# A change to a kernel

A Trainium2 kernel in raw Bass. Each change is traced through the code before it is run; then its result is given, and at the end why.

## The inputs

From the reference program:

~~~python
D_MODEL = 1024
BATCH = 1
SEQ = 1024
DEPTH = 1
EPS = 1e-6
D_CONV = D_MODEL // 2
CONV_K = 3
HEAD_DIM = 64
N_HEADS = (D_MODEL // 2) // HEAD_DIM
N_KV_HEADS = 2
GQA_GROUP = N_HEADS // N_KV_HEADS
D_ATTN = N_HEADS * HEAD_DIM
D_KV = N_KV_HEADS * HEAD_DIM
WINDOW = 128
BLK = 128
D_MIX = D_CONV + D_ATTN
D_IN_PROJ = 3 * D_CONV + D_ATTN + 2 * D_KV
N_EXPERTS = 64
TOP_K = 8
N_GROUPS = 8
TOPK_GROUPS = 4
D_EXPERT = D_MODEL // 4
ROUTED_SCALE = 2.5
MOE_BLK = 128
kernel_name = "hymba_conv_swa_sink_alibi_moe_block"
_drawn_inputs = setup_inputs
def setup_inputs(seed: int = 0) -> dict:
    key = jax.random.key(seed)
    ks = jax.random.split(key, 20)
    f32 = jnp.float32
    nrm = lambda k, shape, scale: jax.random.normal(k, shape, f32) * scale
    gain = lambda k, shape: 1.0 + 0.02 * jax.random.normal(k, shape, f32)
    L = DEPTH
    return {
        "x": jax.random.normal(ks[0], (BATCH, SEQ, D_MODEL), f32),
        "mix_norm_w": gain(ks[1], (L, D_MODEL)),
        "w_in": nrm(ks[2], (L, D_MODEL, D_IN_PROJ), D_MODEL ** -0.5),
        "conv_w": nrm(ks[3], (L, CONV_K, D_CONV), CONV_K ** -0.5),
        "q_norm_w": gain(ks[4], (L, HEAD_DIM)),
        "k_norm_w": gain(ks[5], (L, HEAD_DIM)),
        "sinks": nrm(ks[6], (L, N_HEADS), 0.5),
        "conv_out_norm_w": gain(ks[7], (L, D_CONV)),
        "attn_out_norm_w": gain(ks[8], (L, D_ATTN)),
        "w_out": nrm(ks[9], (L, D_MIX, D_MODEL), D_MIX ** -0.5),
        "ffn_norm_w": gain(ks[10], (L, D_MODEL)),
        "w_router": nrm(ks[11], (L, D_MODEL, N_EXPERTS), D_MODEL ** -0.5),
        "router_bias": nrm(ks[12], (L, N_EXPERTS), 0.01),
        "w_exp_gate": nrm(ks[13], (L, N_EXPERTS, D_MODEL, D_EXPERT), D_MODEL ** -0.5),
        "w_exp_up": nrm(ks[14], (L, N_EXPERTS, D_MODEL, D_EXPERT), D_MODEL ** -0.5),
        "w_exp_down": nrm(ks[15], (L, N_EXPERTS, D_EXPERT, D_MODEL), D_EXPERT ** -0.5),
        "w_sh_gate": nrm(ks[16], (L, D_MODEL, D_EXPERT), D_MODEL ** -0.5),
        "w_sh_up": nrm(ks[17], (L, D_MODEL, D_EXPERT), D_MODEL ** -0.5),
        "w_sh_down": nrm(ks[18], (L, D_EXPERT, D_MODEL), D_EXPERT ** -0.5),
    }
def setup_inputs(seed=0):
    import zlib
    import numpy as np
    out = dict(_drawn_inputs(seed))
    spreads = {}
    factors = {}
    for name, (base, spread) in spreads.items():
        noise = np.random.default_rng([zlib.crc32(name.encode()), seed]).standard_normal(out[name].shape)
        drawn = base * np.exp(spread * noise) if base else spread * noise
        out[name] = __import__('jax').numpy.asarray(drawn.astype(out[name].dtype))
    for name, factor in factors.items():
        out[name] = (out[name] * factor).astype(out[name].dtype)
    return out
~~~

## The kernel

This version passes the check below. Parts that the changes do not touch are left out, as marked.

~~~python
from contextlib import ExitStack
import concourse.bass as bass
from concourse import mybir
F32 = mybir.dt.float32
BF16 = mybir.dt.bfloat16
I32 = mybir.dt.int32
ALU = mybir.AluOpType
ACT = mybir.ActivationFunctionType
AX = mybir.AxisListType
P = 128
EPS = 1e-6
BIG = 1e30
SCALE_ROUTED = 2.5
class Tile:
    def __init__(self, t, par, half):
        self.t, self.par, self.half = t, par, half
    def next(self):
        return Tile(self.t + 1, 1 - self.par, self.half + self.par)
    def prev(self):
        return Tile(self.t - 1, 1 - self.par, self.half - (1 - self.par))
def hymba_moe(nc, x, mix_norm_w, w_in, conv_w, q_norm_w, k_norm_w, sinks, conv_out_norm_w, attn_out_norm_w,
              w_out, ffn_norm_w, w_router, router_bias, w_exp_gate, w_exp_up, w_exp_down, w_sh_gate, w_sh_up,
              w_sh_down, out):
    S, D = x.shape[1], x.shape[2]
    DC = conv_w.shape[2]
    HD = q_norm_w.shape[1]
    NH = sinks.shape[1]
    DA = NH * HD
    DIN = w_in.shape[2]
    DKV = (DIN - 3 * DC - DA) // 2
    NKV = DKV // HD
    HP = NH // NKV
    NE = w_router.shape[2]
    FE = w_exp_gate.shape[3]
    NG, TOPG, TOPK = 8, 4, 8
    EG = NE // NG
    NT = S // P
    KT = D // P
    FT = FE // P
    assert NT == 8 and KT == 8 and NKV == 2 and DC == DA == 512 and FT == 2
    HB = P // 2
    JMAX = S * TOPK // P + NE // 2
    JT = JMAX + 6
    MIN_JOBS = S * TOPK // P
    NSLOT = 4
    NSH = NT
    SLOTW = 3 * KT * FE
    x2, out2 = x[0], out[0]
    mixw_d, convw_d = mix_norm_w[0], conv_w[0]
    with ExitStack() as ctx:
        def sb(name, shape, dt=F32):
            return ctx.enter_context(nc.sbuf_tensor(name, shape, dt))
        def sem(name):
            return ctx.enter_context(nc.semaphore(name))
        u_dram = nc.dram_tensor("u_dram", [S + 2, DC], F32).ap()
        xn_dram = nc.dram_tensor("xn_dram", [S, D], F32).ap()
        x1_dram = nc.dram_tensor("x1_dram", [S, D], F32).ap()
        table = nc.dram_tensor("slot_table", [NE * S, 2], F32).ap()
        psP = ctx.enter_context(nc.psum_tensor("psP", [P, 2, 512], F32))
        psT = ctx.enter_context(nc.psum_tensor("psT", [P, 8, 128], F32))
        psW = ctx.enter_context(nc.psum_tensor("psW", [P, 4, 512], F32))
        WIN = KT * DIN
        wts = sb("wts", [P, WIN + KT * D])
        w_in_sb = wts[:, 0:WIN].rearrange("p (k n) -> p k n", k=KT)
        w_out_sb = wts[:, WIN:WIN + KT * D].rearrange("p (k n) -> p k n", k=KT)
        assert WIN == 3 * SLOTW and KT * D >= SLOTW
        ident = sb("ident", [P, P])
        minus_half = sb("minus_half", [P, 16])
# ... lines 69 to 85 left out
        AREA = 14 * 1024
        area = sb("area", [P, AREA])
        at = [0]
        def cut(words):
            at[0] += words
            assert at[0] <= AREA
            return area[:, at[0] - words:at[0]]
        x_sb = cut(2 * D).rearrange("p (b n) -> p b n", b=2)
        s_sb = cut(NH * 2 * P).rearrange("p (h k) -> p h k", h=NH)
# ... lines 95 to 152 left out
        sg, hh = kv_sb[:, 0, :], kv_sb[:, 1, :]
        hT = cut(FE).rearrange("p (f n) -> p f n", f=FT)
        base = cut(2 * NE)
        tab_i = cut(JT).bitcast(I32)
        tab_w = cut(JT)
        GUW = KT * FE
        up1 = at[0] - gu1_at
        assert up1 >= GUW
        gu1 = area[:, gu1_at:gu1_at + 2 * up1].rearrange("p (m n) -> p m n", m=2)[:, :, 0:GUW]
        cut(GUW - (at[0] - gu1_at - up1))
        gu0 = cut(2 * GUW).rearrange("p (m n) -> p m n", m=2)
        gu_b = [gu0.rearrange("p m (k f) -> p m k f", k=KT), gu1.rearrange("p m (k f) -> p m k f", k=KT)]
        tabB_i = cut(JT)[0:HB, :].bitcast(I32)
        dn_b = wts[:, NSLOT * SLOTW:NSLOT * SLOTW + FT * D]
        cnt_i = sb("cnt_i", [NE, 2], I32)
        nb_row = sb("nb_row", [NE, P], BF16)
# ... lines 169 to 207 left out
        s_soft = sem("soft")
        s_exps = sem("exps")
        s_pT_ready = sem("pT_ready")
        s_o_norm = sem("o_norm")
        s_y_sq = sem("y_sq")
        s_y_rms = sem("y_rms")
        s_y_scaled = sem("y_scaled")
        s_yT_ready = sem("yT_ready")
        s_u_ready = sem("u_ready")
        s_conv = sem("conv")
        s_x1_ready = sem("x1_ready")
        s_x1_sq = sem("x1_sq")
        s_xn_ready = sem("xn_ready")
        s_xnT_ready = sem("xnT_ready")
        s_sigm = sem("sigm")
        s_route = sem("route")
        s_pos_ready = sem("pos_ready")
        s_pre_pe = sem("pre_pe")
        s_post = sem("post")
        s_post_pe = sem("post_pe")
        s_n_jobs = sem("n_jobs_ready")
        s_slots = sem("slots")
        s_jobrow_pe = sem("jobrow_pe")
        s_jobrow = sem("jobrow_ready")
        s_tab_t = sem("tab_t")
        s_tab = sem("tab")
        s_sc_tab = sem("sc_tab")
        s_xg_t = sem("xg_t")
        s_gu = sem("gu")
        s_silu = sem("silu")
        s_h_ready = sem("h_ready")
        s_th = sem("th")
        s_hT_ready = sem("hT_ready")
        s_down = sem("down")
        s_y_ready = sem("y_ready")
        s_xT_ready = sem("xT_ready")
        s_idx_cp = sem("idx_cp")
        s_added = [sem("added_out"), sem("added_x1")]
        s_merged = sem("merged")
        s_jobs_ld = sem("jobs_ld")
        s_gu_copy = sem("gu_copy")
        s_dn_copy = sem("dn_copy")
        s_x_sq = sem("x_sq")
        x_ld = [sem(f"x_ld{b}") for b in range(2)]
        g_ld = [sem(f"g_ld{b}") for b in range(2)]
        r_ld = [sem(f"r_ld{b}") for b in range(2)]
        sh_st = [sem(f"sh_st{b}") for b in range(2)]
        win_ld = [sem(f"win_ld_{g}") for g in ("c", "h", "b", "q", "kv")]
        w_ld = [sem(f"w_ld{b}") for b in range(NSLOT)]
        carried = {e.engine: sem(f"carried_{n}") for n, e in
                   (("sp", nc.sync), ("pool", nc.gpsimd), ("dve", nc.vector))}
        N_CONST = 11
        GROUPS = [("c", DC, DC), ("h", 2 * DC, DC), ("b", 0, DC), ("q", 3 * DC, DA), ("kv", 3 * DC + DA, 2 * DKV)]
        NGR = len(GROUPS)
        N_RT = NG + 17
        N_SL = 5
        CD = 13
        J_TAB = 3
        def front(eng, step):
            step(Tile(0, 0, 0), True, False)
            with eng.Fori(0, (NT - 2) // 2) as i:
                step(Tile(2 * i + 1, 1, i), False, False)
                step(Tile(2 * i + 2, 0, i + 1), False, False)
            step(Tile(NT - 1, 1, NT // 2 - 1), False, True)
        def routed_jobs(eng, c, jobs):
            pairs = eng.value_load(n_jobs[0:1, 2 + c:3 + c], min_val=MIN_JOBS // 2 - c, max_val=JMAX // 2)
            full = eng.value_load(n_jobs[0:1, 4 + c:5 + c], min_val=MIN_JOBS // 4 - c, max_val=JMAX // 4)
            with eng.Fori(0, full) as i:
                jobs(i * 2, (0, 1))
                jobs(i * 2 + 1, (0, 1))
            two = eng.alloc_register(f"two_{c}")
            eng.reg_load(two, n_jobs[0:1, 6 + c:7 + c])
            with eng.If_ne(two, 0):
                jobs(full * 2, (0, 1))
            one = eng.alloc_register(f"one_{c}")
            eng.reg_load(one, n_jobs[0:1, 8 + c:9 + c])
            with eng.If_ne(one, 0):
                jobs(pairs, (0,))
            return one
        def carry(eng):
            eng.sem_inc(carried[eng.engine], 1)
        def bc(ap, shape):
            return ap.to_broadcast(shape)
        block = ctx.enter_context(nc.Block())
        @block.sync
        def _(sp):
            def load_x(T):
                sp.dma_start(x_sb[:, T.par], x2[bass.ds(T.t * P, P), :]).then_inc(x_ld[T.par], 16)
            load_x(Tile(0, 0, 0))
            for g, (_, c0, n) in enumerate(GROUPS):
                sp.dma_start(w_in_sb[:, :, c0:c0 + n], w_in[0].rearrange("(k p) n -> p k n", p=P)[:, :, c0:c0 + n]) \
                  .then_inc(win_ld[g], 16)
                if g == 2:
                    sp.wait_ge(s_const_pool, 15)
            load_x(Tile(1, 1, 0))
            sp.dma_start(w_out_sb, w_out[0].rearrange("(k p) n -> p k n", p=P)).then_inc(s_wout_ld, 16)
            sp.wait_ge(s_const_dve, 5)
            sp.dma_start(table.rearrange("(p q j) c -> p q (j c)", p=P, q=NE * S // (P * P)),
                         bc(tabT[:, 0:P, :].rearrange("p j c -> p (j c)").unsqueeze(1), [P, NE * S // (P * P), 2 * P])) \
              .then_inc(s_init_st, 16)
            sp.dma_start(u_dram[0:2, :], zrow[:, :]).then_inc(s_init_st, 16)
            sp.wait_ge(s_init_st, 32)
            def shift_u(T):
                sp.wait_ge(s_u_ready, T.t + 1)
                sp.dma_start(u_dram[bass.ds(T.t * P + 2, P), :], u_sb).then_inc(s_u_st, 16)
                sp.wait_ge(s_u_st, (T.t + 1) * 16)
                carry(sp)
                sp.wait_ge(s_conv, T.t * 6)
                sp.dma_start(u1, u_dram[bass.ds(T.t * P + 1, P), :]).then_inc(s_u_ld, 16)
                sp.dma_start(u2, u_dram[bass.ds(T.t * P, P), :]).then_inc(s_u_ld, 16)
            shift_u(Tile(0, 0, 0))
            shift_u(Tile(1, 1, 0))
            sp.wait_ge(s_x1_ready, 1)
            load_x(Tile(2, 0, 1))
            with sp.Fori(0, (NT - 2) // 2 - 1) as i:
                for T in (Tile(2 * i + 1, 1, i), Tile(2 * i + 2, 0, i + 1)):
                    shift_u(T.next())
                    sp.wait_ge(s_x1_ready, T.t + 1)
                    load_x(Tile(T.t + 2, T.par, T.half + 1))
            for T in (Tile(NT - 3, 1, NT // 2 - 2), Tile(NT - 2, 0, NT // 2 - 1)):
                shift_u(T.next())
                if T.t == NT - 3:
                    sp.wait_ge(s_x1_ready, T.t + 1)
                    load_x(Tile(NT - 1, 1, NT // 2 - 1))
            def load_w(slot, gate, up, down):
                w = wts[:, slot * SLOTW:(slot + 1) * SLOTW]
                n = KT * FE
                sp.dma_start(w[:, 0:n], gate.rearrange("(p k) f -> p (k f)", k=KT)).then_inc(w_ld[slot], 16)
                sp.dma_start(w[:, n:2 * n], up.rearrange("(p k) f -> p (k f)", k=KT)).then_inc(w_ld[slot], 16)
                sp.dma_start(w[:, 2 * n:3 * n], down.rearrange("(p k) f -> p (k f)", k=FT)).then_inc(w_ld[slot], 16)
            sp.wait_ge(s_proj, NT * NGR)
            load_w(0, w_sh_gate[0], w_sh_up[0], w_sh_down[0])
            load_w(1, w_exp_gate[0, 0], w_exp_up[0, 0], w_exp_down[0, 0])
            load_w(2, w_exp_gate[0, 1], w_exp_up[0, 1], w_exp_down[0, 1])
            def shared_rows(j, par):
                sp.dma_start(xg[:, par], xn_dram[bass.ds(j * P, P), :]).then_inc(r_ld[par], 16)
            sp.wait_ge(s_x1_ready, NT)
            sp.wait_ge(s_xn_st, 16 * (NT - 1))
            shared_rows(0, 0)
            shared_rows(1, 1)
            sp.wait_ge(s_xn_st, 16 * NT)
            sp.wait_ge(s_x1_st, 16 * NT)
            sp.wait_ge(s_pv, NT)
            load_w(3, w_exp_gate[0, 2], w_exp_up[0, 2], w_exp_down[0, 2])
            def shared_out(j, par):
                sp.wait_ge(s_y_ready, j + 1)
                sp.dma_start(out2[bass.ds(j * P, P), :], ysb[:, par]).then_inc(sh_st[par], 16)
            for j in range(NSH):
                if j + 2 < NSH:
                    sp.wait_ge(s_xg_t, j + 1)
                    shared_rows(j + 2, j % 2)
                if j >= 1:
                    shared_out(j - 1, (j - 1) % 2)
            def load_e(e, slot):
                load_w(slot, w_exp_gate[0, bass.ds(e, 1)].rearrange("a k f -> (a k) f"),
                       w_exp_up[0, bass.ds(e, 1)].rearrange("a k f -> (a k) f"),
                       w_exp_down[0, bass.ds(e, 1)].rearrange("a k f -> (a k) f"))
            sp.wait_ge(s_down, NSH)
            load_e(3, 0)
            shared_out(NSH - 1, (NSH - 1) % 2)
            sp.wait_ge(s_n_jobs, 4)
            with sp.Fori(0, (NE - NSLOT) // NSLOT) as i:
                for k in range(NSLOT):
                    e = i * NSLOT + NSLOT + k
                    ended_at = sp.value_load(jend_i[0:1, bass.ds(e - NSLOT, 1)], min_val=0, max_val=JMAX)
                    sp.wait_ge(s_down, ended_at + NSH)
                    load_e(e, (k + 1) % NSLOT)
            n = sp.value_load(n_jobs[0:1, 0:1], min_val=MIN_JOBS, max_val=JMAX)
            for b in range(2):
                sp.wait_ge(s_added[b], n * 16)
            sp.wait_ge(s_merged, 8 * S // P)
            carry(sp)
        @block.gpsimd
        def _(pool):
            def const(dst, src):
                pool.dma_start(dst, src, allow_slow_non_contiguous=True).then_inc(s_const_ld, 16)
            pool.dma_start(mixw[:, :], mix_norm_w[0].rearrange("(k p) -> p k", p=P),
                           allow_slow_non_contiguous=True).then_inc(s_mixw_ld, 16)
            nc.gpsimd.memset(minus_half[:, :], -0.5).then_inc(s_const_pool, 1)
            nc.gpsimd.memset(ident[:, :], 0.0).then_inc(s_const_pool, 1)
            pool.wait_ge(s_const_pool, 2)
            nc.gpsimd.affine_select(out=ident[:, :], in_=ident[:, :], compare_op=ALU.not_equal, fill=1.0, base=0,
                                    pattern=[[-1, P]], channel_multiplier=1).then_inc(s_const_pool, 1)
            def rsqrt(out_, in_, n, sem_, before):
                pool.wait_ge(sem_, before)
                nc.gpsimd.tensor_tensor(out_, in_, minus_half[:, 0:n], ALU.pow).then_inc(sem_, 1)
            def rsqrt_x(T):
                rsqrt(st_x[:, 2:3], st_x[:, 1:2], 1, s_x_rms, T.t * 2 + 1)
            rsqrt_x(Tile(0, 0, 0))
            const(outw[:, 0:KT // 2], conv_out_norm_w[0].rearrange("(k p) -> p k", p=P))
            const(outw[:, KT // 2:KT], attn_out_norm_w[0].rearrange("(k p) -> p k", p=P))
            for h in range(NKV):
                const(qw[h * HD:(h + 1) * HD, :], q_norm_w[0].rearrange("(p a) -> p a", a=1))
                const(kw[h * HD:(h + 1) * HD, :], k_norm_w[0].rearrange("(p a) -> p a", a=1))
            const(sink[:, :], sinks[0].partition_broadcast(P))
            const(convw[:, :, :].rearrange("p k n -> p (k n)"), conv_w[0].rearrange("k n -> (k n)").partition_broadcast(P))
            const(ffnw[:, :], ffn_norm_w[0].partition_broadcast(P))
            const(rbias[:, :], router_bias[0].partition_broadcast(P))
            const(wr[:, :, :].rearrange("p k n -> p (k n)"), w_router[0].rearrange("(p k) n -> p (k n)", k=KT))
            nc.gpsimd.memset(ones_bf[:, :], 1.0).then_inc(s_const_pool, 1)
            nc.gpsimd.memset(tri_bf[:, :], 1.0).then_inc(s_const_pool, 1)
            nc.gpsimd.memset(upper_bf[:, :], 1.0).then_inc(s_const_pool, 1)
            nc.gpsimd.memset(gtri[:, :, :], 1.0).then_inc(s_const_pool, 1)
            pool.wait_ge(s_const_pool, 7)
            nc.gpsimd.affine_select(out=tri_bf[:, :], in_=tri_bf[:, :], compare_op=ALU.is_gt, fill=0.0, base=0,
                                    pattern=[[1, P]], channel_multiplier=-1).then_inc(s_const_pool, 1)
            nc.gpsimd.affine_select(out=upper_bf[:, 0:NE], in_=upper_bf[:, 0:NE], compare_op=ALU.is_gt, fill=0.0,
                                    base=0, pattern=[[1, NE]], channel_multiplier=-1).then_inc(s_const_pool, 1)
            nc.gpsimd.affine_select(out=upper_bf[:, NE:2 * NE], in_=upper_bf[:, NE:2 * NE], compare_op=ALU.is_ge,
                                    fill=0.0, base=0, pattern=[[1, NE]], channel_multiplier=-1) \
                .then_inc(s_const_pool, 1)
            nc.gpsimd.affine_select(out=gtri[:, :, :], in_=gtri[:, :, :], compare_op=ALU.is_gt, fill=0.0, base=0,
                                    pattern=[[1, NG], [-1, NG]], channel_multiplier=0).then_inc(s_const_pool, 1)
            nc.gpsimd.iota(dist_i, pattern=[[-P, 2], [-1, P]], base=P, channel_multiplier=1) \
                .then_inc(s_const_pool, 1)
# ... lines 423 to 426 left out
            def store(T):
                pool.wait_ge(s_xn_ready, (T.t + 1) * 3)
                pool.dma_start(xn_dram[bass.ds(T.t * P, P), :], xn).then_inc(s_xn_st, 16)
                pool.dma_start(x1_dram[bass.ds(T.t * P, P), :], x1).then_inc(s_x1_st, 16)
            def rsqrt_qk(T):
                rsqrt(st_q[:, 2, :], st_q[:, 1, :], NH + NKV, s_qk_norm, T.t * 8 + 5)
            def rsqrt_y(T):
                rsqrt(st_y[:, 2, :], st_y[:, 1, :], 2, s_y_rms, T.t * 2 + 1)
            def rsqrt_xn(T):
                rsqrt(st_n[:, 2:3], st_n[:, 1:2], 1, s_xn_ready, T.t * 3 + 1)
            def scatter_slots(t):
                if t == 0:
                    pool.wait_ge(s_init_st, 32)
                pool.wait_ge(s_slots, N_SL * (t + 1))
                for j in range(8):
                    n = t * 8 + j
                    pool.indirect_dma_start(out=table[:, :],
                                            out_offset=bass.IndirectOffsetOnAxis(ap=slot_i[:, n:n + 1], axis=0),
                                            in_=pay[:, t, j, :], in_offset=None).then_inc(s_sc_tab, 16)
# ... lines 446 to 468 left out
            def gather(j, par, copies):
                pool.wait_ge(s_xg_t, j - 1)
                nc.gpsimd.tensor_copy(gidx[:, par:par + 1], tab_i[:, bass.ds(j - NSH, 1)]).then_inc(s_idx_cp, 1)
                pool.wait_ge(s_idx_cp, copies + 1)
                carry(pool)
                pool.indirect_dma_start(out=xg[:, par], out_offset=None, in_=xn_dram[:, :],
                                        in_offset=bass.IndirectOffsetOnAxis(ap=gidx[:, par:par + 1], axis=0),
                                        bounds_check=S - 1, oob_is_err=False).then_inc(g_ld[par], 16)
# ... lines 477 to 499 left out
            def jobs(i, ks):
                for k in ks:
                    j = i * 2 + (NSH + k)
                    gather(j + 4, k, i * 6 + (4 + 3 * k))
                    scatter(j, k, i * 6 + (5 + 3 * k))
# ... lines 505 to 517 left out
        def _(pe):
            def mm(out_, lhsT, rhs, start, stop):
                return nc.tensor.matmul(out_, lhsT, rhs, start=start, stop=stop)
            def t_x(T):
                pe.wait_ge(s_x_scaled, T.t + 1)
                for k in range(KT):
                    i = nc.tensor.transpose(psT[:, k, :], xs[:, k * P:(k + 1) * P], ident[:, :])
                i.then_inc(s_tx, 1)
# ... lines 526 to 535 left out
            def t_qk(T):
                pe.wait_ge(s_qk_norm, (T.t + 1) * 8)
                for hp in range(HP):
                    nc.tensor.transpose(psT[:, hp, :], qn[:, hp * P:(hp + 1) * P], ident[:, :])
                nc.tensor.transpose(psT[:, HP, :], kn[:, :], ident[:, :]).then_inc(s_tqk, 1)
# ... lines 541 to 553 left out
            def t_p(T, first):
                pe.wait_ge(s_exps, (T.t + 1) * 9)
                for h in range(NH):
                    for half in range(1 if first else 0, 2):
                        n = h * 2 + half
                        i = nc.tensor.transpose(psW[:, n // 4, (n % 4) * P:(n % 4 + 1) * P],
                                                s_sb[:, h, half * P:(half + 1) * P], ident[:, :])
                i.then_inc(s_pt, 1)
            def p_v(T, first):
                pe.wait_ge(s_pT_ready, T.t + 1)
                for h in range(NH):
                    v = slice(DKV + (h // HP) * HD, DKV + (h // HP + 1) * HD)
                    o = psW[:, 0, h * HD:(h + 1) * HD]
                    if not first:
                        mm(o, pT[:, 2 * h, :], kv_sb[:, 1 - T.par, v], True, False)
                    i = mm(o, pT[:, 2 * h + 1, :], kv_sb[:, T.par, v], first, True)
                i.then_inc(s_pv, 1)
            def t_y(T):
                pe.wait_ge(s_y_scaled, (T.t + 1) * 2)
                for k in range(KT):
                    i = nc.tensor.transpose(psT[:, k, :], ys[:, k * P:(k + 1) * P], ident[:, :])
                i.then_inc(s_ty, 1)
            def out_project(T, n):
                if n == 0:
                    pe.wait_ge(s_yT_ready, T.t + 1)
                for k in range(KT):
                    i = mm(psW[:, 2 + n, :], yT[:, k, :], w_out_sb[:, k, n * 512:(n + 1) * 512], k == 0, k == KT - 1)
                if n == 1:
                    i.then_inc(s_outproj, 1)
            def t_xn(T):
                pe.wait_ge(s_xn_ready, (T.t + 1) * 3)
                for k in range(KT):
                    i = nc.tensor.transpose(psT[:, k, :], xn[:, k * P:(k + 1) * P], ident[:, :])
                i.then_inc(s_txn, 1)
            def router(T):
                pe.wait_ge(s_xnT_ready, T.t + 1)
                for k in range(KT):
                    i = mm(psW[:, 1, 0:NE], xnT[:, k, :], wr[:, k, :], k == 0, k == KT - 1)
                i.then_inc(s_logits, 1)
            def position(T):
                pe.wait_ge(s_route, (T.t + 1) * N_RT)
                mm(psW[:, 1, 0:NE], ones_bf[:, :], msum[:, bass.ds(T.t, 1), :].rearrange("p a e -> p (a e)"),
                   True, False)
                mm(psW[:, 1, 0:NE], tri_bf[:, :], m_all[:, bass.ds(T.t, 1), :].rearrange("p a e -> p (a e)"),
                   False, False)
                mm(psW[:, 1, 0:NE], ones_bf[:, :], eo_bf[:, :], False, True).then_inc(s_position, 1)
            def step(T, first, last):
                N, B = T.next(), T.prev()
# ... lines 602 to 622 left out
                    pe.wait_ge(s_uT_ready, N.t + 1)
                t_y(T)
                if not last:
                    project(N, 4)
                if not first:
                    position(B)
                if first:
                    pe.wait_ge(s_wout_ld, 16)
                out_project(T, 0)
                if not last:
                    t_qk(N)
                out_project(T, 1)
            def t_job(j, par, loads, nth):
                pe.wait_ge(loads[par], nth * 16)
                if not (isinstance(j, int) and j == 0):
                    pe.wait_ge(s_xT_ready, j)
                for k in range(KT):
                    i = nc.tensor.transpose(psT[:, k, :], xg[:, par, k * P:(k + 1) * P], ident[:, :])
                i.then_inc(s_xg_t, 1)
            def gate_up(j, par, ks=range(KT)):
                if 0 in ks:
                    pe.wait_ge(s_xT_ready, j + 1)
                    if j >= 2:
                        pe.wait_ge(s_h_ready, j - 1)
                w = wts[:, 0:2 * GUW].rearrange("p (m k f) -> p m k f", m=2, k=KT)
                for k in ks:
                    i = mm(psP[:, par, :].rearrange("p (m f) -> p m f", m=2), xT[par][:, k, :], w[:, :, k, :], k == 0,
                           k == KT - 1)
                if KT - 1 in ks:
                    i.then_inc(s_gu, 1)
            def gate_up_halves(j, par, w0):
                pe.wait_ge(s_xT_ready, j + 1)
                pe.wait_ge(s_h_ready, j - 1)
                pe.wait_ge(s_gu_copy, j - (NSH - 1))
                w = wts[:, bass.ds(w0, 2 * GUW)].rearrange("p (m k f) -> p m k f", m=2, k=KT)
                for k in range(KT):
                    mm(psP[0:HB, par, :].rearrange("p (m f) -> p m f", m=2), xT[par][:, k, 0:HB], w[:, :, k, :], k == 0,
                       k == KT - 1)
                    i = mm(psP[HB:P, par, :].rearrange("p (m f) -> p m f", m=2), xT[par][:, k, HB:P], gu_b[par][:, :, k, :],
                           k == 0, k == KT - 1)
                i.then_inc(s_gu, 1)
            def t_h(j):
                pe.wait_ge(s_h_ready, j + 1)
                for f in range(FT):
                    i = nc.tensor.transpose(psW[:, 0, f * P:(f + 1) * P], hh[:, f * P:(f + 1) * P], ident[:, :])
                i.then_inc(s_th, 1)
            def down(j):
                pe.wait_ge(s_hT_ready, j + 1)
                if j >= 1:
                    pe.wait_ge(s_y_ready, j)
                for n in range(2):
                    for f in range(FT):
                        o = 2 * GUW + f * D + n * 512
                        i = mm(psW[:, 2 + n, :], hT[:, f, :], wts[:, o:o + 512], f == 0, f == FT - 1)
                i.then_inc(s_down, 1)
            def down_halves(j, w0):
                pe.wait_ge(s_hT_ready, j + 1)
                pe.wait_ge(s_y_ready, j)
                pe.wait_ge(s_dn_copy, j - (NSH - 2))
                for n in range(2):
                    for f in range(FT):
                        o = f * D + n * 512
                        mm(psW[0:HB, 2 + n, :], hT[:, f, 0:HB], wts[:, bass.ds(w0 + (2 * GUW + o), 512)], f == 0,
                           f == FT - 1)
                        i = mm(psW[HB:P, 2 + n, :], hT[:, f, HB:P], dn_b[:, o:o + 512], f == 0, f == FT - 1)
                i.then_inc(s_down, 1)
            pe.wait_ge(s_const_pool, 3)
            T0 = Tile(0, 0, 0)
            t_x(T0)
            for g in range(NGR):
                pe.wait_ge(win_ld[g], 16)
                project(T0, g)
            t_qk(T0)
            pe.wait_ge(s_const_ld, 16 * N_CONST)
            front(pe, step)
            TL = Tile(NT - 1, 1, NT // 2 - 1)
            t_xn(TL)
            router(TL)
            pe.wait_ge(s_xnT_ready, NT)
            t_job(0, 0, r_ld, 1)
            pe.wait_ge(s_proj_out, NT * NGR)
            pe.wait_ge(w_ld[0], 48)
            gate_up(0, 0)
            position(TL)
            t_job(1, 1, r_ld, 1)
            gate_up(1, 1, range(0, 2))
            pe.wait_ge(s_pos_ready, NT)
            mm(psW[0:NE, 1, 0:1], msum[:, NT, :], ones_bf[:, 0:1], True, True).then_inc(s_pre_pe, 1)
            gate_up(1, 1, range(2, 4))
            pe.wait_ge(s_post, 4)
            mm(psW[:, 0, 0:2 * NE], nb_row[:, :], upper_bf[:, :], True, True)
            mm(psW[0:NE, 0, 2 * NE:2 * NE + 1], upper_bf[:, NE:2 * NE], nb2[:, 1:2], True, True) \
                .then_inc(s_post_pe, 1)
            gate_up(1, 1, range(4, 6))
            pe.wait_ge(s_post, 6)
            mm(psW[:, 1, 0:2 * JT], ones_bf[0:NE, :], ended[:, :], True, True)
            mm(psW[0:JMAX, 1, 256:258], ended[:, 0:JMAX], nb2[:, :], True, True)
            mm(psW[0:JMAX, 1, 258:260], ended[:, JT:JT + JMAX], nb2[:, :], True, True).then_inc(s_post_pe, 1)
            gate_up(1, 1, range(6, KT))
            pe.wait_ge(s_post, 7)
            t_h(0)
            for j in range(1, NSH):
                if j >= 2:
                    gate_up(j, j % 2)
                else:
                    t_job(2, 0, r_ld, 2)
                down(j - 1)
                q = j + 2
                if q < NSH:
                    t_job(q, q % 2, r_ld, q // 2 + 1)
                else:
                    t_job(q, q % 2, g_ld, 1)
                if j == J_TAB:
                    pe.wait_ge(s_jobs_ld, 32)
                    pe.wait_ge(s_post_pe, 6)
                    pe.wait_ge(s_jobrow, 4)
                    for n, (j0, c) in enumerate(((0, 0), (0, 1), (HB, 0))):
                        i = nc.tensor.transpose(psW[:, 1, n * P:(n + 1) * P], tabT[:, j0:j0 + P, c], ident[:, :])
                    i.then_inc(s_tab_t, 1)
                t_h(j)
            pe.wait_ge(s_n_jobs, 4)
            n = pe.value_load(n_jobs[0:1, 0:1], min_val=MIN_JOBS, max_val=JMAX)
            def jobs(i, ks):
                for k in ks:
                    r = i * 2 + k
                    was = pe.value_load(ring_i[0:1, bass.ds(r, 1)], min_val=0, max_val=NE)
                    now = pe.value_load(ring_i[0:1, bass.ds(r + 1, 1)], min_val=1, max_val=NE)
                    for sl in range(NSLOT):
                        loads = (now + (NSLOT - sl)) // NSLOT
                        pe.wait_ge(w_ld[sl], (loads + (1 >> loads)) * 48)
                    gate_up_halves(r + NSH, k, (now % NSLOT) * SLOTW)
                    down_halves(r + NSH - 1, (was % NSLOT) * SLOTW)
                    t_job(r + NSH + 2, k, g_ld, i + 2)
                    t_h(r + NSH)
            routed_jobs(pe, 0, jobs)
            last = pe.value_load(ring_i[0:1, bass.ds(n, 1)], min_val=0, max_val=NE)
            down_halves(n + (NSH - 1), (last % NSLOT) * SLOTW)
        @block.scalar
        def _(act):
            A = nc.scalar.activation
            def x_square(T):
                act.wait_ge(x_ld[T.par], (T.half + 1) * 16)
                A(junk[:, :], x_sb[:, T.par], ACT.Square, accum_out=st_x[:, 0:1]).then_inc(s_x_sq, 1)
            def x_scale(T):
                act.wait_ge(s_x_rms, (T.t + 1) * 2)
                if not isinstance(T.t, int) or T.t >= 1:
                    act.wait_ge(s_tx, T.t)
                A(xs, x_sb[:, T.par], ACT.Copy, scale=st_x[:, 2:3]).then_inc(s_x_scaled, 1)
            def read_group(T, g):
                name, _, n = GROUPS[g]
                bank = (NGR * T.par + g) % 2
                dst = {"c": c_sb, "h": h_sb, "b": b_sb, "q": q_sb}.get(name)
                if name == "kv":
                    dst = kv_sb[:, T.par, :]
                zero = isinstance(T.t, int) and T.t == 0
                if not zero:
                    if name == "c":
                        act.wait_ge(s_conv, T.t * 6)
                        act.wait_ge(s_u_st, T.t * 16)
                    if name == "h":
                        act.wait_ge(s_u_ready, T.t)
                    if name == "b":
                        act.wait_ge(s_conv, T.t * 6)
                    if name in "qkv":
                        act.wait_ge(s_qk_norm, T.t * 8)
                    if name == "kv":
                        act.wait_ge(s_pv, T.t)
                act.wait_ge(s_proj, T.t * NGR + g + 1)
                A(dst, psP[:, bank, 0:n], ACT.Copy).then_inc(s_proj_out, 1)
            def read_qk(T, first):
                act.wait_ge(s_tqk, T.t + 1)
                if not first:
                    act.wait_ge(s_scores, T.t)
                A(qT[:, :, :], psT[:, 0:HP, :], ACT.Copy, scale=qw[:, 0:1]).then_inc(s_qkT, 1)
                A(kT[:, T.par, :], psT[:, HP, :], ACT.Copy, scale=kw[:, 0:1]).then_inc(s_qkT, 1)
            def exps(T, first):
                a = P if first else 0
                act.wait_ge(s_soft, (T.t + 1) * 5)
                for h in range(NH):
                    A(s_sb[:, h, a:2 * P], s_sb[:, h, a:2 * P], ACT.Exp, bias=st_s[:, 2, h:h + 1],
                      accum_out=st_s[:, 4, h:h + 1]).then_inc(s_exps, 1)
                A(st_s[:, 5, :], st_s[:, 3, :], ACT.Exp).then_inc(s_exps, 1)
# ... lines 805 to 816 left out
            def y_square(T):
                act.wait_ge(s_conv, (T.t + 1) * 6)
                A(junk[:, 0:DC], y_conv, ACT.Square, accum_out=st_y[:, 0, 0:1]).then_inc(s_y_sq, 1)
                act.wait_ge(s_o_norm, (T.t + 1) * 3)
                A(junk[:, DC:2 * DC], y_attn, ACT.Square, accum_out=st_y[:, 0, 1:2]).then_inc(s_y_sq, 1)
            def y_scale(T, first):
                act.wait_ge(s_y_rms, (T.t + 1) * 2)
                if not first:
                    act.wait_ge(s_xn_ready, T.t * 3)
                    act.wait_ge(s_x1_st, T.t * 16)
                    act.wait_ge(s_txn, T.t)
                    act.wait_ge(s_xn_st, T.t * 16)
                A(ys[:, 0:DC], y_conv, ACT.Copy, scale=st_y[:, 2, 0:1]).then_inc(s_y_scaled, 1)
                A(ys[:, DC:2 * DC], y_attn, ACT.Copy, scale=st_y[:, 2, 1:2]).then_inc(s_y_scaled, 1)
            def x1_square(T):
                act.wait_ge(s_x1_ready, T.t + 1)
                A(junk[:, :], x1, ACT.Square, accum_out=st_n[:, 0:1]).then_inc(s_x1_sq, 1)
            def read_xn(T):
                act.wait_ge(s_txn, T.t + 1)
                act.wait_ge(s_outproj, T.t + 1)
                A(xnT, psT[:, :, :], ACT.Copy).then_inc(s_xnT_ready, 1)
            def sigmoid(T):
                act.wait_ge(s_logits, T.t + 1)
                act.wait_ge(s_yT_ready, T.t + 1)
                A(sc[:, :], psW[:, 1, 0:NE], ACT.Sigmoid).then_inc(s_sigm, 1)
            def step(T, first, last):
                N, B = T.next(), T.prev()
# ... lines 844 to 874 left out
            TL = Tile(NT - 1, 1, NT // 2 - 1)
            read_xn(TL)
            sigmoid(TL)
            def silu(j, par):
                act.wait_ge(s_gu, j + 1)
                if not (isinstance(j, int) and j == 0):
                    act.wait_ge(s_h_ready, j)
                A(sg, psP[:, par, 0:FE], ACT.Silu).then_inc(s_silu, 1)
            def read_h(j):
                act.wait_ge(s_th, j + 1)
                if not (isinstance(j, int) and j == 0):
                    act.wait_ge(s_down, j)
                A(hT.rearrange("p f n -> p (f n)"), psW[:, 0, 0:FE], ACT.Copy).then_inc(s_hT_ready, 1)
            def read_y(j, par, static):
                act.wait_ge(s_down, j + 1)
                if static:
                    act.wait_ge(sh_st[0], 8 * NSH)
                    act.wait_ge(sh_st[1], 8 * NSH)
                else:
                    act.wait_ge(s_added[0], (j - (NSH + 1)) * 16)
                    act.wait_ge(s_added[1], (j - (NSH + 1)) * 16)
                A(ysb[:, par], psW[:, 2:4, :].rearrange("p a n -> p (a n)"), ACT.Copy).then_inc(s_y_ready, 1)
# ... lines 897 to 907 left out
            def jobs(i, ks):
                for k in ks:
                    j = i * 2 + (NSH + 2 + k)
                    silu(j, k)
                    read_y(j - 1, 1 - k, False)
                    read_h(j)
# ... lines 914 to 919 left out
        def _(dve):
            V = nc.vector
            def mean_eps(tmp, src, n, sem_):
                V.tensor_scalar(tmp, src, 1.0 / n, EPS, ALU.mult, ALU.add).then_inc(sem_, 1)
# ... lines 924 to 950 left out
            def x_rms(T):
                dve.wait_ge(s_x_sq, T.t + 1)
                mean_eps(st_x[:, 1:2], st_x[:, 0:1], D, s_x_rms)
            def read_uT(T):
                dve.wait_ge(s_tx, T.t + 1)
                if not (isinstance(T.t, int) and T.t == 0):
                    dve.wait_ge(s_proj, T.t * NGR)
                V.tensor_tensor(uT, psT[:, :, :], bc(mixw[:, :].unsqueeze(2), [P, KT, P]), ALU.mult) \
                 .then_inc(s_uT_ready, 1)
            def u_mul(T):
                dve.wait_ge(s_proj_out, T.t * NGR + 2)
                V.tensor_tensor(u_sb, c_sb, h_sb, ALU.mult).then_inc(s_u_ready, 1)
# ... lines 963 to 1036 left out
            def y_rms(T):
                dve.wait_ge(s_y_sq, (T.t + 1) * 2)
                mean_eps(st_y[:, 1, :], st_y[:, 0, :], DC, s_y_rms)
            def read_yT(T):
                dve.wait_ge(s_ty, T.t + 1)
                if not (isinstance(T.t, int) and T.t == 0):
                    dve.wait_ge(s_logits, T.t)
                V.tensor_tensor(yT, psT[:, :, :], bc(outw[:, :].unsqueeze(2), [P, KT, P]), ALU.mult) \
                 .then_inc(s_yT_ready, 1)
            def x1_add(T):
                dve.wait_ge(s_outproj, T.t + 1)
                V.tensor_tensor(x1, psW[:, 2:4, :].rearrange("p a n -> p (a n)"), x_sb[:, T.par], ALU.add) \
                 .then_inc(s_x1_ready, 1)
# ... lines 1050 to 1061 left out
                def done(i, wait=True):
                    i.then_inc(s_route, 1)
                    n[0] += 1
                    if wait:
                        dve.wait_ge(s_route, b + n[0])
# ... lines 1067 to 1098 left out
            def read_pos(T):
                dve.wait_ge(s_position, T.t + 1)
                V.scalar_tensor_tensor(out=addr[:, :], in0=psW[:, 1, 0:NE], scalar=1.0,
                                       in1=m_all[:, bass.ds(T.t, 1), :].rearrange("p a e -> p (a e)"), op0=ALU.add,
                                       op1=ALU.mult).then_inc(s_pos_ready, 1)
# ... lines 1104 to 1118 left out
            def step(T, first, last):
                N, B = T.next(), T.prev()
# ... lines 1121 to 1151 left out
            def read_xT(j, par):
                dve.wait_ge(s_xg_t, j + 1)
                if not (isinstance(j, int) and j < 2):
                    dve.wait_ge(s_gu, j - 1)
                V.tensor_copy(xT[par], psT[:, :, :]).then_inc(s_xT_ready, 1)
            def h_mul(j, par, w):
                dve.wait_ge(s_silu, j + 1)
                if not (isinstance(j, int) and j == 0):
                    dve.wait_ge(s_th, j)
                V.scalar_tensor_tensor(out=hh.rearrange("t (f p) -> t p f", f=FT),
                                       in0=sg.rearrange("t (p f) -> t p f", f=FT), scalar=w,
                                       in1=psP[:, par, FE:2 * FE].rearrange("t (p f) -> t p f", f=FT),
                                       op0=ALU.mult, op1=ALU.mult).then_inc(s_h_ready, 1)
            front(dve, step)
            TL = Tile(NT - 1, 1, NT // 2 - 1)
# ... lines 1167 to 1182 left out
            dve.wait_ge(s_x1_st, 16 * NT)
            dve.wait_ge(s_post_pe, 1)
            V.tensor_copy(jend_col[:, :], psW[0:NE, 0, 2 * NE:2 * NE + 1]).then_inc(s_post, 1)
            dve.wait_ge(s_post, 5)
            V.tensor_scalar(ended[:, :], iota_j[:, :], jend_col[:, 0:1], None, ALU.is_ge).then_inc(s_post, 1)
            V.tensor_copy(base, psW[:, 0, 0:2 * NE]).then_inc(s_post, 1)
            V.memset(ring_i[:, 0:1], 0).then_inc(s_post, 1)
            dve.wait_ge(s_post, 8)
            V.tensor_scalar(jend_f[:, :], base[:, NE:2 * NE], 1.0, None, ALU.add).then_inc(s_post, 1)
            dve.wait_ge(s_post, 9)
            V.tensor_scalar(jend_i[:, :], jend_f[:, :], 1, None, ALU.arith_shift_right).then_inc(s_post_pe, 1)
            dve.wait_ge(s_post_pe, 3)
            V.tensor_copy(jobrow[:, 0:4], psW[0:JMAX, 1, 256:260]).then_inc(s_jobrow_pe, 1)
            dve.wait_ge(s_jobrow_pe, 1)
            for b in range(2):
                V.scalar_tensor_tensor(out=jobrow[:, 4 + b:5 + b], in0=jobrow[:, 2 * b:2 * b + 1],
                                       scalar=float(S // HB), in1=iota_p[0:JMAX, b:b + 1], op0=ALU.mult,
                                       op1=ALU.add).then_inc(s_jobrow, 1)
            dve.wait_ge(s_jobrow, 2)
            for b in range(2):
                V.tensor_tensor(jobrow_i[:, b:b + 1], jobrow[:, 4 + b:5 + b], jobrow[:, 2 * b + 1:2 * b + 2],
                                ALU.subtract).then_inc(s_jobrow, 1)
            V.tensor_scalar(ring_i[:, 1:JT + 1], psW[:, 1, 0:JT], 1.0, float(NE), ALU.add, ALU.min) \
             .then_inc(s_post_pe, 1)
            V.tensor_scalar(ringB_i[:, :], psW[:, 1, JT:2 * JT], 1.0, float(NE), ALU.add, ALU.min) \
             .then_inc(s_post_pe, 1)
            dve.wait_ge(s_post_pe, 4)
            V.tensor_scalar(n_jobs[:, 0:1], jend_i[:, NE - 1:NE], 0.0, None, ALU.add).then_inc(s_post_pe, 1)
            dve.wait_ge(s_post_pe, 6)
            V.tensor_scalar(n_jobs[:, 1:2], n_jobs[:, 0:1], -2.0, None, ALU.add).then_inc(s_post, 1)
            dve.wait_ge(s_post, 10)
            V.tensor_scalar(n_jobs[:, 2:4], n_jobs[:, 0:2], 1, None, ALU.arith_shift_right).then_inc(s_n_jobs, 1)
            V.tensor_scalar(n_jobs[:, 4:6], n_jobs[:, 0:2], 2, None, ALU.arith_shift_right).then_inc(s_n_jobs, 1)
            dve.wait_ge(s_n_jobs, 2)
            V.scalar_tensor_tensor(out=n_jobs[:, 6:8], in0=n_jobs[:, 4:6], scalar=-2.0, in1=n_jobs[:, 2:4],
                                   op0=ALU.mult, op1=ALU.add).then_inc(s_n_jobs, 1)
            V.scalar_tensor_tensor(out=n_jobs[:, 8:10], in0=n_jobs[:, 2:4], scalar=-2.0, in1=n_jobs[:, 0:2],
                                   op0=ALU.mult, op1=ALU.add).then_inc(s_n_jobs, 1)
            def read_tab():
                dve.wait_ge(s_tab_t, 1)
                V.tensor_copy(tab_i, psW[:, 1, 0:JT]).then_inc(s_tab, 1)
                V.tensor_copy(tab_w, psW[:, 1, P:P + JT]).then_inc(s_tab, 1)
                V.tensor_copy(tabB_i, psW[0:HB, 1, 2 * P:2 * P + JT]).then_inc(s_tab, 1)
            def read_shared(j, par):
                dve.wait_ge(s_down, j + 1)
                if j >= 2:
                    dve.wait_ge(sh_st[par], 16 * (j // 2))
                V.tensor_copy(ysb[:, par], psW[:, 2:4, :].rearrange("p a n -> p (a n)")).then_inc(s_y_ready, 1)
            def copy_gu(r, par):
                e = dve.value_load(ringB_i[0:1, bass.ds(r, 1)], min_val=1, max_val=NE)
                for sl in range(NSLOT):
                    loads = (e + (NSLOT - sl)) // NSLOT
                    dve.wait_ge(w_ld[sl], (loads + (1 >> loads)) * 48)
                V.tensor_copy(gu_b[par].rearrange("p m k f -> p m (k f)"),
                              wts[:, bass.ds((e % NSLOT) * SLOTW, 2 * GUW)].rearrange("p (m n) -> p m n", m=2)) \
                 .then_inc(s_gu_copy, 1)
            def copy_dn(r):
                e = dve.value_load(ringB_i[0:1, bass.ds(r, 1)], min_val=1, max_val=NE)
                dve.wait_ge(s_down, r + NSH)
                V.tensor_copy(dn_b, wts[:, bass.ds((e % NSLOT) * SLOTW + 2 * GUW, FT * D)]).then_inc(s_dn_copy, 1)
            dve.wait_ge(w_ld[0], 48)
            V.tensor_copy(dn_b, wts[:, 2 * GUW:2 * GUW + FT * D]).then_inc(s_dn_copy, 1)
            dve.wait_ge(s_post_pe, 5)
            h_mul(0, 0, one_col[:, 0:1])
            for j in range(1, NSH):
                h_mul(j, j % 2, one_col[:, 0:1])
                if j == 1:
                    read_xT(2, 0)
                read_shared(j - 1, (j - 1) % 2)
                read_xT(j + 2, j % 2)
                if j == J_TAB:
                    read_tab()
                if j == NSH - 2:
                    copy_gu(0, 0)
            dve.wait_ge(s_tab, 3)
            copy_gu(1, 1)
            h_mul(NSH, 0, tab_w[:, 0:1])
            read_shared(NSH - 1, (NSH - 1) % 2)
            read_xT(NSH + 2, 0)
            copy_dn(0)
            copy_gu(2, 0)
            h_mul(NSH + 1, 1, tab_w[:, 1:2])
            read_xT(NSH + 3, 1)
            copy_dn(1)
            copy_gu(3, 1)
            def jobs(i, ks):
                for k in ks:
                    r = i * 2 + (2 + k)
                    h_mul(r + NSH, k, tab_w[:, bass.ds(r, 1)])
                    read_xT(r + (NSH + 2), k)
                    copy_dn(r)
                    copy_gu(r + 2, k)
            routed_jobs(dve, 1, jobs)
_INS = ["x", "mix_norm_w", "w_in", "conv_w", "q_norm_w", "k_norm_w", "sinks", "conv_out_norm_w", "attn_out_norm_w",
        "w_out", "ffn_norm_w", "w_router", "router_bias", "w_exp_gate", "w_exp_up", "w_exp_down", "w_sh_gate",
        "w_sh_up", "w_sh_down"]
def kernel(**inputs):
    import numpy as _np
    import concourse.bacc as _bacc
    from concourse import mybir as _mybir
    from concourse.bass_utils import run_bass_kernel_spmd as _run
    nc = _bacc.Bacc("TRN2", target_bir_lowering=False, num_devices=1)
    arrays, args = {}, []
    for name in _INS:
        a = _np.ascontiguousarray(inputs[name])
        arrays[f"in_{name}_dram"] = a
        args.append(nc.dram_tensor(f"in_{name}_dram", a.shape, _mybir.dt.from_np(a.dtype), kind="ExternalInput").ap())
    shape = inputs["x"].shape
    args.append(nc.dram_tensor("out_0_dram", shape, _mybir.dt.from_np(_np.dtype("float32")),
                               kind="ExternalOutput").ap())
    hymba_moe(nc, *args)
    r = _run(nc, [arrays], core_ids=[0])
    return r.results[0]["out_0_dram"]
~~~

## The check

Each version is built for the chip and then run in the instruction-level simulator with its race detector on. The run must end, and the outputs must be finite and agree with the reference within bounds. A version can fail by a data race, a semaphore race, a deadlock, NaN or inf, wrong values, a read of memory that it has not written, or a refusal by the build. The simulator fills memory that was never written with NaN and refuses most reads of bytes that still belong to an earlier tile.

## Change 1, to the kernel above

~~~diff
--- before.py
+++ after.py
@@ -253,7 +253,8 @@
         r_ld = [sem(f"r_ld{b}") for b in range(2)]
         sh_st = [sem(f"sh_st{b}") for b in range(2)]
         win_ld = [sem(f"win_ld_{g}") for g in ("c", "h", "b", "q", "kv")]
-        w_ld = [sem(f"w_ld{b}") for b in range(NSLOT)]
+        gu_ld = [sem(f"gu_ld{b}") for b in range(NSLOT)]
+        dn_ld = [sem(f"dn_ld{b}") for b in range(NSLOT)]
         carried = {e.engine: sem(f"carried_{n}") for n, e in
                    (("sp", nc.sync), ("pool", nc.gpsimd), ("dve", nc.vector))}
         N_CONST = 11
@@ -329,12 +330,16 @@
                 if T.t == NT - 3:
                     sp.wait_ge(s_x1_ready, T.t + 1)
                     load_x(Tile(NT - 1, 1, NT // 2 - 1))
+            def load_gu(slot, gate, up):
+                w = wts[:, slot * SLOTW:slot * SLOTW + 2 * GUW]
+                sp.dma_start(w[:, 0:GUW], gate.rearrange("(p k) f -> p (k f)", k=KT)).then_inc(gu_ld[slot], 16)
+                sp.dma_start(w[:, GUW:2 * GUW], up.rearrange("(p k) f -> p (k f)", k=KT)).then_inc(gu_ld[slot], 16)
+            def load_dn(slot, down):
+                w = wts[:, slot * SLOTW + 2 * GUW:(slot + 1) * SLOTW]
+                sp.dma_start(w, down.rearrange("(p k) f -> p (k f)", k=FT)).then_inc(dn_ld[slot], 16)
             def load_w(slot, gate, up, down):
-                w = wts[:, slot * SLOTW:(slot + 1) * SLOTW]
-                n = KT * FE
-                sp.dma_start(w[:, 0:n], gate.rearrange("(p k) f -> p (k f)", k=KT)).then_inc(w_ld[slot], 16)
-                sp.dma_start(w[:, n:2 * n], up.rearrange("(p k) f -> p (k f)", k=KT)).then_inc(w_ld[slot], 16)
-                sp.dma_start(w[:, 2 * n:3 * n], down.rearrange("(p k) f -> p (k f)", k=FT)).then_inc(w_ld[slot], 16)
+                load_gu(slot, gate, up)
+                load_dn(slot, down)
             sp.wait_ge(s_proj, NT * NGR)
             load_w(0, w_sh_gate[0], w_sh_up[0], w_sh_down[0])
             load_w(1, w_exp_gate[0, 0], w_exp_up[0, 0], w_exp_down[0, 0])
@@ -358,20 +363,20 @@
                     shared_rows(j + 2, j % 2)
                 if j >= 1:
                     shared_out(j - 1, (j - 1) % 2)
-            def load_e(e, slot):
-                load_w(slot, w_exp_gate[0, bass.ds(e, 1)].rearrange("a k f -> (a k) f"),
-                       w_exp_up[0, bass.ds(e, 1)].rearrange("a k f -> (a k) f"),
-                       w_exp_down[0, bass.ds(e, 1)].rearrange("a k f -> (a k) f"))
+            def expert(w, e):
+                return w[0, bass.ds(e, 1)].rearrange("a k f -> (a k) f")
             sp.wait_ge(s_down, NSH)
-            load_e(3, 0)
-            shared_out(NSH - 1, (NSH - 1) % 2)
+            load_w(0, w_exp_gate[0, 3], w_exp_up[0, 3], w_exp_down[0, 3])
             sp.wait_ge(s_n_jobs, 4)
             with sp.Fori(0, (NE - NSLOT) // NSLOT) as i:
                 for k in range(NSLOT):
                     e = i * NSLOT + NSLOT + k
+                    slot = (k + 1) % NSLOT
                     ended_at = sp.value_load(jend_i[0:1, bass.ds(e - NSLOT, 1)], min_val=0, max_val=JMAX)
+                    sp.wait_ge(s_gu, ended_at + NSH)
+                    load_gu(slot, expert(w_exp_gate, e), expert(w_exp_up, e))
                     sp.wait_ge(s_down, ended_at + NSH)
-                    load_e(e, (k + 1) % NSLOT)
+                    load_dn(slot, expert(w_exp_down, e))
             n = sp.value_load(n_jobs[0:1, 0:1], min_val=MIN_JOBS, max_val=JMAX)
             for b in range(2):
                 sp.wait_ge(s_added[b], n * 16)
@@ -668,6 +673,7 @@
                 i.then_inc(s_th, 1)
             def down(j):
                 pe.wait_ge(s_hT_ready, j + 1)
+                pe.wait_ge(dn_ld[0], 16)
                 if j >= 1:
                     pe.wait_ge(s_y_ready, j)
                 for n in range(2):
@@ -701,7 +707,7 @@
             pe.wait_ge(s_xnT_ready, NT)
             t_job(0, 0, r_ld, 1)
             pe.wait_ge(s_proj_out, NT * NGR)
-            pe.wait_ge(w_ld[0], 48)
+            pe.wait_ge(gu_ld[0], 32)
             gate_up(0, 0)
             position(TL)
             t_job(1, 1, r_ld, 1)
@@ -747,9 +753,6 @@
                     r = i * 2 + k
                     was = pe.value_load(ring_i[0:1, bass.ds(r, 1)], min_val=0, max_val=NE)
                     now = pe.value_load(ring_i[0:1, bass.ds(r + 1, 1)], min_val=1, max_val=NE)
-                    for sl in range(NSLOT):
-                        loads = (now + (NSLOT - sl)) // NSLOT
-                        pe.wait_ge(w_ld[sl], (loads + (1 >> loads)) * 48)
                     gate_up_halves(r + NSH, k, (now % NSLOT) * SLOTW)
                     down_halves(r + NSH - 1, (was % NSLOT) * SLOTW)
                     t_job(r + NSH + 2, k, g_ld, i + 2)
@@ -1228,19 +1231,22 @@
                 if j >= 2:
                     dve.wait_ge(sh_st[par], 16 * (j // 2))
                 V.tensor_copy(ysb[:, par], psW[:, 2:4, :].rearrange("p a n -> p (a n)")).then_inc(s_y_ready, 1)
+            def loaded(ld, e, n):
+                for sl in range(NSLOT):
+                    loads = (e + (NSLOT - sl)) // NSLOT
+                    dve.wait_ge(ld[sl], (loads + (1 >> loads)) * n)
             def copy_gu(r, par):
                 e = dve.value_load(ringB_i[0:1, bass.ds(r, 1)], min_val=1, max_val=NE)
-                for sl in range(NSLOT):
-                    loads = (e + (NSLOT - sl)) // NSLOT
-                    dve.wait_ge(w_ld[sl], (loads + (1 >> loads)) * 48)
+                loaded(gu_ld, e, 32)
                 V.tensor_copy(gu_b[par].rearrange("p m k f -> p m (k f)"),
                               wts[:, bass.ds((e % NSLOT) * SLOTW, 2 * GUW)].rearrange("p (m n) -> p m n", m=2)) \
                  .then_inc(s_gu_copy, 1)
             def copy_dn(r):
                 e = dve.value_load(ringB_i[0:1, bass.ds(r, 1)], min_val=1, max_val=NE)
                 dve.wait_ge(s_down, r + NSH)
+                loaded(dn_ld, e, 16)
                 V.tensor_copy(dn_b, wts[:, bass.ds((e % NSLOT) * SLOTW + 2 * GUW, FT * D)]).then_inc(s_dn_copy, 1)
-            dve.wait_ge(w_ld[0], 48)
+            dve.wait_ge(dn_ld[0], 16)
             V.tensor_copy(dn_b, wts[:, 2 * GUW:2 * GUW + FT * D]).then_inc(s_dn_copy, 1)
             dve.wait_ge(s_post_pe, 5)
             h_mul(0, 0, one_col[:, 0:1])
~~~

### Trace

1. The diff, hunk by hunk.
 - Semaphores: `w_ld` (4) becomes `gu_ld` (4) and `dn_ld` (4).
 - SP loads: `load_gu` (two DMAs, +32) and `load_dn` (one DMA, +16) write the same ranges of `wts`; `load_w` calls both.
 - SP tail: `load_e(3, 0)` becomes `load_w(0, ...[0, 3])`; the line `shared_out(NSH - 1, (NSH - 1) % 2)` is deleted; the expert loop gates gate/up on `s_gu` and down on `s_down`.
 - PE `down`: new `pe.wait_ge(dn_ld[0], 16)`.
 - PE prologue: `w_ld[0], 48` becomes `gu_ld[0], 32`.
 - PE `jobs`: the four `w_ld` waits go.
 - DVE: `loaded(ld, e, n)`; `copy_gu` uses `gu_ld`, `copy_dn` gains `dn_ld`, the first `dn_b` copy waits `dn_ld[0], 16`.

2. Names, ranges and budget. `GUW = KT * FE` = 2048, equal to the old `n`, and `SLOTW` = 6144, so gate is 0:2048, up 2048:4096, down 4096:6144 of the slot, as before. `GUW` is assigned before the block bodies. Four more semaphores are needed; the Trainium skill gives 256 per NeuronCore, and the printed list is far below that. No memory grows. Closed.

3. Do the threshold formulas fit the new counts? `loads = (e + (NSLOT - sl)) // NSLOT`, raised to 1 when 0. For e=1: slot 0 gives 1 (the shared weights), slot 1 gives 1, slots 2 and 3 give 0 and become 1. For e=4: slot 0 gives 2 (shared, then expert 3). For e=64: slot 0 gives 17, which is shared plus experts 3, 7, ..., 63, that is 1+16. Multiplying by 32 and by 16 matches two gate/up DMAs and one down DMA per load. Full counts are awaited, as DMA completion needs. Closed by that arithmetic.

4. PE lost its own load waits. Is the A half of job r still ordered after its load? `gate_up_halves(r + NSH, ...)` waits `s_gu_copy` >= r+1, which is `copy_gu(r)`. That copy waited on all four `gu_ld` up to expert `ringB_i[r]`. `ring_i[r+1]` is the expert of the first half block and `ringB_i[r]` that of the second: both count experts ended, plus 1, the second at a later half block, so A is not above B. The load of A is therefore covered through DVE. For r=0 the count is 1, for r=1 it is 2. Closed by `pe.wait_ge(s_gu_copy, j - (NSH - 1))`.

5. The same question for down. `down_halves(j)` waits `s_dn_copy` >= j-6. For j=7 that is 1, the initial copy from slot 0, which waited `dn_ld[0]` >= 16. For j=8 it is 2, `copy_dn(0)`, which now waits `loaded(dn_ld, ringB_i[0], 16)`. For j=n+7 it is n+1, `copy_dn(n-1)`. The shared `down(j)` for j=0..6 has its own new wait. Closed.

6. Can `load_gu` overwrite gate/up weights still being read? Expert e replaces expert e-4 in the slot. `s_gu` >= jend[e-4]+8 means the gate/up of routed jobs 0..jend-1 has finished; PE matmuls complete in program order. Those matmuls also waited for `copy_gu` of the same jobs, so DVE has finished reading too. Later jobs have A and B experts above e-4. The down weights occupy other columns and wait on `s_down` >= jend+8, which through `s_dn_copy` covers DVE's read as well. For the first expert in slot 0, `s_down` >= 8 covers shared job 7. Closed.

7. Could the new order of SP waits hang? SP loads gate/up on the earlier event `s_gu`, then waits the same `s_down` value as before. DVE's `copy_dn(r)` now waits for down weights that the old `copy_gu(r)` already awaited two jobs earlier. Every added wait is weaker or later than the one it replaces. No cycle appears here.

8. The deleted line. Is row tile 7 of the shared output stored anywhere else? The loop is `for j in range(NSH):` with `if j >= 1: shared_out(j - 1, (j - 1) % 2)`. For j=0 nothing, for j=1 tile 0, for j=4 tile 3, for j=7 tile 6. The loop ends there. Tile 7 was stored only by the deleted call. `shared_out` is local to the SP function, that function is printed whole, and no hunk puts the call back.

9. What counts on that store? `shared_out` increments `sh_st[par]` by 16. Parity 0: tiles 0, 2, 4, 6, final value 64. Parity 1: tiles 1, 3, 5, final value 48. DVE's `read_shared(7, 1)` waits `sh_st[1]` >= 16*(7//2) = 48, which is met. ACT's `read_y(..., static)` waits `sh_st[0]` >= 8*NSH = 64 and `sh_st[1]` >= 64. The second can never be met at 48.

10. Is the static branch reached? The printed ACT `jobs` passes `False` for `read_y(j - 1, 1 - k, False)` with j starting at NSH+2, so it covers routed jobs from NSH+1 on. The output of job NSH must be read before, in lines 897 to 907, which are left out. The non-static branch would ask for (NSH - (NSH+1))*16 = -16 there, so the `static` branch exists for these first reads: they reuse `ysb`, and they gate the accumulation into `out` on the shared stores. The exact call is not printed, but nothing else would use that branch.

11. Consequence. ACT stops at `act.wait_ge(sh_st[1], 8 * NSH)`; `s_y_ready` stays at 8. PE's `down_halves(9, ...)` waits `s_y_ready` >= 9 and stops, so `s_down` stops; `copy_dn` on DVE and the expert loop on SP stop in turn, and SP's final `s_added` waits are never met. If the static read did not occur, rows 896 to 1023 of `out` would still lack the store the accumulation builds on.

12. Weighing. The split of the weight semaphores and the removal of PE's waits hold by steps 3 to 7. The deleted `shared_out` leaves `sh_st[1]` at 48 against a wait for 64 on every schedule. The hang precedes any use of the missing rows, because the first routed output never leaves PSUM. The forecast is a deadlock.

Verdict before the run: it deadlocks (chance of passing: 3 in 100).

### Result

The version deadlocked.

~~~text
DeadlockException: Deadlock detected!
simulate(): machine quiescent with 6 timeline(s) still parked — deadlock:
  The program has branches, so an instruction said to be still to come may never run.
  Core 0: ACT is stuck at I-3716 (Activation, kernel.py:899): sh_st1 (Sem178) is 48 and must be >= 64. Everything found on this core that adds to it has run; SP I-227 (DMACopy, kernel.py:359) is the last in program order.
  Core 0: PL is stuck at I-731 (EventSemaphore, just before kernel.py:504): sh_st1 (Sem178) is 48 and must be >= 64. Everything found on this core that adds to it has run; SP I-227 (DMACopy, kernel.py:359) is the last in program order.
  Core 0: DVE is stuck at I-5256 (RegisterAlu, just before kernel.py:1164): silu (Sem156) is 10 and must be >= 11. ACT I-3753 (Activation, kernel.py:885) would add 1, but comes 13 instructions after I-3716, where ACT is stuck; 6 more instructions would add to it.
  Core 0: SP is stuck at I-295 (DMACopy, kernel.py:339): down (Sem160) is 9 and must be >= 10. PE I-2326 (Matmult, kernel.py:525) adds 1 on each pass of its loop, and PE is stuck in that loop at I-2602; 7 more instructions would add to it.
  Core 0: PE is stuck at I-2602 (EventSemaphore, just before kernel.py:525): hT_ready (Sem159) is 9 and must be >= 10. ACT I-3719 (Activation, kernel.py:890) would add 1, but comes 2 instructions after I-3716, where ACT is stuck; 7 more instructions would add to it.
~~~

## Trying a fix

Steps 8 to 11 found this. The deleted `shared_out(NSH - 1, (NSH - 1) % 2)` leaves `sh_st1` at 48, where ACT's `act.wait_ge(sh_st[1], 8 * NSH)` and PL both ask for 64. The PE, DVE and SP lines follow from ACT's stop; restoring the store supplies the missing 16.

~~~diff
--- before.py
+++ after.py
@@ -368,4 +368,5 @@
             sp.wait_ge(s_down, NSH)
             load_w(0, w_exp_gate[0, 3], w_exp_up[0, 3], w_exp_down[0, 3])
+            shared_out(NSH - 1, (NSH - 1) % 2)
             sp.wait_ge(s_n_jobs, 4)
             with sp.Fori(0, (NE - NSLOT) // NSLOT) as i:
~~~

The fourth odd tile store brings `sh_st[1]` to 64, releasing ACT and PL, and writes the last shared rows. Its `s_y_ready` wait is for 8, which the run evidently passed. `s_gu` covers only job jend-1, whereas the old `s_down` wait also followed the next job's load waits. Whether an expert without rows could expose unordered loads is left open here; there are about 128 rows per expert. Chance of passing: 88 in 100.

The patched version passed the check.

The run confirms the restored store. The patch cures the fault and gives up none of the split; the patched version was not run on a chip. What the forecast leaves open for an expert without rows is closed for gate/up and for down: in a left-out line the count is raised by `ALU.max` to at least 1.0 before the half blocks are counted, so every expert has at least one half block. `s_gu` >= `ended_at + NSH` follows `copy_gu(ended_at - 1)`, which awaited `gu_ld` up to expert e-4 or later. For down the same holds. `s_down` >= `ended_at + NSH` follows `copy_dn(ended_at - 1)`. Job `ended_at - 1` holds the last half block of e-4, so the `dn_ld` waits of that copy cover the down load of e-4. Issue order does not order two DMA writes, but this wait does: `load_dn` of e is issued only after that load is complete. Before the change, PE's `w_ld` waits for the next job covered it too. The pass by itself does not show an expert without rows safe; these waits do.

## Why change 1 failed

A wait for a fixed count needs that many increments from the whole program: with 16 per store and four tiles of each parity, `8 * NSH` counts all eight shared stores. Before the change, the call after the loop supplied the last one, since the loop stores one tile behind. By the code's own arithmetic a chip would hang too, since no instruction can raise the semaphore (not run).

The trace in hindsight. The forecast was right, and steps 8 and 9 decided it. Step 10 rested on left-out lines for the static call; ACT's wait in the message bears it out.

Step 11 is false in "PE's `down_halves(9, ...)` waits `s_y_ready` >= 9 and stops". The message parks PE on `hT_ready`, 9 against 10: in `down_halves`, `pe.wait_ge(s_hT_ready, j + 1)` comes before the `s_y_ready` wait. The same step's "`copy_dn` on DVE" is not where DVE stops either: DVE is parked on `silu`, 10 against 11, the wait of `h_mul` for job 10, which comes before `copy_dn(2)`.

Step 12 rests the split and the removal of PE's waits on steps 3 to 7, and step 6 looks only at reads of the old weights, not at the order of two down loads into one slot, which the waits named above settle. The patched version shows the split loads pass for the inputs of the check, and no more.

To carry over. When a change rewrites a block of DMA calls, list every deleted call that increments a semaphore and recount the value that each such semaphore reaches against each wait on it, including waits on other engines.
